# A change to a kernel

A Trainium2 kernel in raw Bass. Each change is traced through the code before it is run; then its result is given, and at the end why.

## The inputs

From the reference program:

~~~python
D_MODEL = 1024
BATCH = 1
SEQ = 256
DEPTH = 4
N_MIXERS = 3
EPS = 1e-6
D_FF = -(-8 * D_MODEL // (3 * 256)) * 256
FOURIER_GROUP = 128
N_FOURIER_GROUPS = D_MODEL // FOURIER_GROUP
S5_GROUP = 16
S5_GROUPS = D_MODEL // S5_GROUP
S5_STATE = 64
S5_DT_MIN = 1e-3
S5_DT_MAX = 1e-1
HEAD_DIM = 64
HEADS_PER_GROUP = D_MODEL // HEAD_DIM
DILATED_GROUPS = ((128, 1), (512, 4), (2048, 16))
N_ATTN_GROUPS = len(DILATED_GROUPS)
N_ATTN_HEADS = N_ATTN_GROUPS * HEADS_PER_GROUP
QKV_WIDTH = N_ATTN_GROUPS * 3 * HEADS_PER_GROUP * HEAD_DIM
ATTN_OUT = HEADS_PER_GROUP * HEAD_DIM
NUM_BUCKETS = 32
MAX_DISTANCE = 1024
N_LAYERS_A = (DEPTH + 2) // 3
N_LAYERS_B = (DEPTH + 1) // 3
N_LAYERS_C = DEPTH // 3
DEPTH_2 = 2
SSD_HEADS = 16
SSD_HEAD_DIM = 64
D_SSD = SSD_HEADS * SSD_HEAD_DIM
SSD_GROUPS = 2
SSD_STATE = 128
SSD_CONV = 4
SSD_CHUNK = 256
CONV_DIM = D_SSD + 2 * SSD_GROUPS * SSD_STATE
ATT_HEADS = 8
ATT_HEAD_DIM = 128
D_ATT = ATT_HEADS * ATT_HEAD_DIM
IDX_HEADS = 8
def setup_inputs(seed=0):
    out = dict(first_inputs(seed))
    for name, value in second_inputs(seed + 1).items():
        if name != "x":
            out[name + "_2"] = value
    return out
def setup_inputs(seed=0):
    import zlib
    import numpy as np
    out = dict(_drawn_inputs(seed))
    spreads = {}
    factors = {'s5_lambda_re': 34.821,
     'attn_q_gain': 4.033,
     'attn_k_gain': 4.183,
     'norm_ffn1_2': 5.644,
     'norm_mix_2': 2.824,
     'conv_b_2': 11.276,
     'ssd_norm_2': 19.682,
     'norm_ffn2_2': 7.997,
     'final_norm_2': 8.055,
     'd_skip_2': 8.0}
    for name, (base, spread) in spreads.items():
        noise = np.random.default_rng([zlib.crc32(name.encode()), seed]).standard_normal(out[name].shape)
        drawn = base * np.exp(spread * noise) if base else spread * noise
        out[name] = jnp.asarray(drawn.astype(out[name].dtype))
    for name, factor in factors.items():
        out[name] = (out[name] * factor).astype(out[name].dtype)
    return out
~~~

## The kernel

This version passes the check below. Parts that the changes do not touch are left out, as marked.

~~~python
import itertools
from contextlib import ExitStack
import numpy as np
import concourse.bass as bass
from concourse import mybir
from concourse.alu_op_type import AluOpType as ALU
F32 = mybir.dt.float32
F32R = mybir.dt.float32r
ACT = mybir.ActivationFunctionType
AX = mybir.AxisListType
P = 128
D = 1024
S = 256
# ... lines 14 to 28 left out
HEADS = 16
E = 64
GROUPS = ((128, 1), (512, 4), (2048, 16))
NG = len(GROUPS)
BUCKETS = 32
MAX_DISTANCE = 1024
HB = 4
SSD_H = 16
SSD_P = 64
SSD_G = 2
# ... lines 39 to 45 left out
ROPE_D = P // 4
# ... lines 47 to 95 left out
def build(nc, A, out, stop=None):
# ... lines 97 to 99 left out
    for n, (st, after) in enumerate(zip(stages, stages[1:] + [{}])):
# ... lines 101 to 103 left out
    with ExitStack() as ctx:
        def sb(name, shape, dt=F32):
            return ctx.enter_context(nc.sbuf_tensor(name, shape, dt))
        def sem(name):
            return ctx.enter_context(nc.semaphore(name))
# ... lines 109 to 116 left out
        eps = sb("eps", [P, 1])
# ... lines 118 to 126 left out
        ident = sb("ident", [P, P])
        rope = sb("rope", [P, 4, S])
        arena = sb("arena", [P, 20672])
        psum = ctx.enter_context(nc.psum_tensor("psum", [P, 8, 512], F32))
        bank = [psum[:, i, :] for i in range(8)]
# ... lines 132 to 190 left out
        e_loaded = sem("e_loaded")
        e_made = sem("e_made")
        e_stored = sem("e_stored")
        qk_sq_ready = sem("qk_sq_ready")
# ... lines 195 to 200 stand in the diff
        bias_loaded = [sem(f"bias_loaded{i}") for i in range(3)]
        sc_ready = sem("sc_ready")
        sc_biased = sem("sc_biased")
        max_ready = sem("max_ready")
# ... lines 205 to 209 left out
        pt_copied = sem("pt_copied")
        o_ready = sem("o_ready")
        o_copied = sem("o_copied")
# ... lines 213 to 283 left out
        NC = 8
# ... lines 285 to 287 left out
            def take(cls, n):
                cls.at += n
                return arena[:, cls.at - n:cls.at]
# ... lines 291 to 338 left out
        def s5_table(r, ahead, d, f):
            c0 = f * NC + d * NC // 2
            cols = slice(c0, c0 + NC // 2)
            if d == 0:
                tab = s5.pow[:, r, ahead:ahead + S5_T, cols]
            else:
                tab = s5.pow[:, r, S5_T - 1 + ahead:(ahead - 1 if ahead else None):-1, cols]
            return tab.rearrange("p k c -> p c k").unsqueeze(3).to_broadcast([P, NC // 2, S5_T, S5_P])
        def s5_over_rows(v, d, f):
            c0 = f * NC + d * NC // 2
            return v[:, c0:c0 + NC // 2, :].unsqueeze(2).to_broadcast([P, NC // 2, S5_T, S5_P])
        def s5_part(v, d):
            return v[:, d * NC // 2:(d + 1) * NC // 2, :].rearrange("p c (k m) -> p c k m", k=S5_T)
        assert all(d % 2 == 0 for _, d in GROUPS[1:]) and GROUPS[0][1] == 1
        UNITS = 2 * HB
# ... lines 354 to 361 stand in the diff
                return []
            more = PANELS - UNITS
            p = (hb + 1) * PANELS
            return list(range(p, p + more + 1)) if s == 0 else [p + more + s]
        def da_panel(p):
            hb, i = divmod(p, PANELS)
            return hb, i, hb * QK + i if i < QK else hb * NG + i - QK
        class da:
            at = 0
            @classmethod
            def take(cls, n):
                cls.at += n
                return arena[:, cls.at - n:cls.at]
# ... lines 375 to 381 stand in the diff
        da.bias = da.take(3 * NG * S).rearrange("p (b g k) -> p b g k", b=3, g=NG)
        da.pair_ones = da.take(P)
        da.gain = da.take(2 * NG)
        n_units = HEADS * 2
        da.stat = da.take(4 * n_units).rearrange("p (r u) -> p r u", r=4)
        e_at, e_w = 9 * S, 2 * S
        da.rel = arena[0:BUCKETS, e_at:e_at + NG * HEADS]
        e_at += NG * HEADS
        da.onehot = arena[0:BUCKETS, e_at:e_at + e_w]
        da.mask = arena[0:NG * HEADS, e_at + e_w:e_at + 2 * e_w]
        da.e = arena[0:NG * HEADS, e_at + 2 * e_w:e_at + 3 * e_w]
        assert e_at + 3 * e_w <= 4096
        e_dram = nc.dram_tensor("bias_by_distance", (NG * HEADS, 2 * S), F32, kind="Internal").ap()
# ... lines 395 to 398 left out
            def take(cls, n):
                cls.at += n
                assert cls.at <= arena.shape[1], cls.at
                return arena[:, cls.at - n:cls.at]
# ... lines 403 to 415 left out
        mx.col = mx.take(CONV_T * (CONV + 1) + KT + KT + 3)
        mx.convw = mx.col[:, 0:CONV_T * CONV].rearrange("p (c k) -> p c k", c=CONV_T)
# ... lines 418 to 439 left out
        mx.at = qi_at
# ... lines 441 to 444 left out
        mx.at = raw_at
        mx.yatt = mx.take(KT * S).rearrange("p (c s) -> p c s", c=KT)
        mx.pt = mx.take(2 * S).rearrange("p (b s) -> p b s", b=2)
# ... lines 448 to 454 left out
        RELUS = 8
# ... lines 456 to 472 left out
        def _(sp):
            sp.dma_start(x[:, :, :], A["x"].rearrange("(c p) t -> p c t", p=P)).then_inc(x_loaded, 16)
            sp.dma_start(gains[:, :], A["gains"]).then_inc(const_loaded, 16)
            sp.dma_start(ident[:, :], A["ident"]).then_inc(const_loaded, 16)
            sp.dma_start(s5.par, A["s5_lam"].rearrange("p (r c) -> p r c", r=3)).then_inc(const_loaded, 16)
            for n in range(SLOTS):
                sp.dma_start(raw[:, n, :], A["panels"][n]).then_inc(panel_loaded[n], 16)
# ... lines 480 to 484 left out
            def panel_rounds(first, count):
                with sp.Fori(0, count) as i:
                    for k in range(SLOTS):
                        sp.wait_ge(lo_ready, i * SLOTS + first * SLOTS + k + 1)
                        sp.dma_start(raw[:, k, :], A["panels"][bass.ds(i * SLOTS + (SLOTS + first * SLOTS + k), 1), :, :]
                                     .rearrange("o p n -> p (o n)")).then_inc(panel_loaded[k], 16)
            if any(st["kind"] == "s5" for st in stages):
# ... lines 492 to 494 left out
                for n in range(s5_n0 + 2, s5_n0 + 5):
# ... lines 496 to 502 left out
                    sp.dma_start(raw[:, n % SLOTS, :], A["panels"][n]).then_inc(panel_loaded[n % SLOTS], 16)
# ... lines 504 to 506 left out
            for n in range(SLOTS * (rounds + 1), n_panels + 1):
                sp.wait_ge(lo_ready, n - SLOTS + 1)
                sp.dma_start(raw[:, n % SLOTS, :], A["panels"][n]).then_inc(panel_loaded[n % SLOTS], 16)
# ... lines 510 to 520 left out
        def _(pool):
            pool.memset(ones[:, :], 1.0).then_inc(const_set, 1)
            pool.memset(eps[:, :], EPS).then_inc(const_set, 1)
            pool.memset(eps_head[:, :], E * EPS).then_inc(const_set, 1)
# ... lines 525 to 530 left out
            def dilated_mixer(st):
                pool.wait_ge(x_ready, st["xr"])
                pool.dma_start(da.pair_ones, A["pair_ones"]).then_inc(e_loaded, 16)
                pool.dma_start(da.gain, A["qk_gain"]).then_inc(e_loaded, 16)
                if mixes:
# ... lines 536 to 542 stand in the diff
                    pool.dma_start(da.bias[:, u % 3], src).then_inc(bias_loaded[u % 3], 16)
                if mixes:
                    rope_cosines()
            n_prep = 0
            def then(*ins):
                nonlocal n_prep
                for q in ins:
# ... lines 550 to 552 left out
            def s5_prepare():
# ... lines 554 to 575 left out
                for k in (1, 2, 4):
                    f0, f1 = (p[:, r, k].unsqueeze(1).to_broadcast([P, k, S5_G]) for r in range(2))
# ... lines 578 to 624 left out
            def mix_loads(st):
                pool.wait_ge(x_ready, st["xr"])
                i = st["i"]
                pool.dma_start(mx.col, A["mix_col"][i]).then_inc(mix_loaded, 16)
# ... lines 629 to 634 left out
            def turn_heads(st):
# ... lines 636 to 639 left out
                for r in range(KT):
# ... lines 641 to 645 left out
                    for half in range(2):
                        rows = [slice(m * ROPE_D // 2, (m + 1) * ROPE_D // 2) for m in (half, 1 - half)]
                        pool.dma_start(swap[rows[0]], part[rows[1]]).then_inc(halves_swapped, 16)
# ... lines 649 to 655 left out
            def s5_mixer(st):
# ... lines 657 to 665 left out
                for n, f in enumerate(W_POOL):
                    if n:
                        pool.wait_ge(s5_wp_ready, n)
                    for d in range(2):
# ... lines 670 to 679 left out
                        ins = pool.tensor_tensor(w_im, w_im, tmp[:, 1], ALU.subtract)
# ... lines 681 to 697 left out
        def _(a):
# ... lines 699 to 712 left out
            def norm(st):
                n = st["norm"]
                a.wait_ge(x_loaded, 16)
                if st["late"]:
# ... lines 717 to 719 left out
                    for b in range(4):
# ... lines 721 to 723 left out
                        for c in (2 * b, 2 * b + 1):
                            ins = a.activation(h_hi[:, c], x[:, c], ACT.Copy, scale=gains[:, n * KT + c:n * KT + c + 1])
# ... lines 726 to 798 left out
            def s5_mixer(st):
                def factors(f):
                    if f == 1:
                        a.wait_ge(lo_ready, st["n0"] + 2)
                    for q in range(4):
                        n = s5_use("T", f) + q
                        a.wait_ge(s5_fill, n + 1)
                        a.activation(s5.win[f % 2][:, 4 * q:4 * q + 4, :], s5_bank(n)[:, :].rearrange(
                            "p (m q) -> p m q", m=4), ACT.Copy).then_inc(s5_evac, 1)
                def lags(f):
                    n = s5_use("K", f)
                    a.wait_ge(s5_fill, n + 1)
                    a.activation(s5.kc, s5_bank(n)[:, 0:LAGS * S5_P], ACT.Copy).then_inc(s5_evac, 1)
                def toeplitz(f):
                    for q in range(2):
                        n = s5_use("C", f) + q
                        a.wait_ge(s5_fill, n + 1)
                        a.activation(s5.tc[:, :, 4 * q:4 * q + 4, :].rearrange("p g i m -> p i g m"), s5_bank(n)[:, :].rearrange(
                            "p (i g m) -> p i g m", i=4, g=KT), ACT.Copy).then_inc(s5_evac, 1)
                def inputs(f):
                    n = s5_use("I", f)
                    a.wait_ge(s5_fill, n + 1)
                    a.activation(s5.z[:, :, f * NC:(f + 1) * NC, :], s5_bank(n)[:, :].rearrange(
                        "p (r c k) -> p r c k", r=2, c=NC), ACT.Copy).then_inc(s5_evac, 1)
# ... lines 823 to 829 left out
                for b in (0, 2):
                    a.activation(s5.u[:, b].rearrange("p g f c -> p (g f c)"), bank[b][:, :], ACT.Copy).then_inc(s5_u_copied, 1)
# ... lines 832 to 838 left out
                for b in range(2):
                    a.activation(s5.zbd[:, b].rearrange("p r c n -> p (r c) n"), zeros[:, 0:2 * S5_C].bitcast(F32).unsqueeze(
                        1).to_broadcast([P, 2 * NC, 2 * S5_C]), ACT.Copy).then_inc(s5_zeroed, 1)
                for f in range(KT):
                    a.activation(h[:, f], h[:, f], ACT.Copy, scale=s5.d[:, f:f + 1]).then_inc(s5_hd_ready, 1)
# ... lines 844 to 846 left out
                for n, f in enumerate(W_ORDER):
                    if n >= 2:
                        a.wait_ge(s5_out_ready, n - 1)
                    for d in range(2):
                        for e in range(2):
# ... lines 852 to 854 left out
                            a.activation(s5.zbd[half, n % 2, :, 4 * d:4 * d + 4, at:at + S5_C - 1],
                                         z[:, :, :, 0:S5_C - 1] if d == 0 else z[:, :, :, S5_C - 2::-1],
                                         ACT.Copy).then_inc(s5_spread, 1)
                for b in range(4):
# ... lines 859 to 861 left out
                    a.activation(h_hi[:, 2 * b:2 * b + 2, :], h[:, 2 * b:2 * b + 2, :], ACT.Copy).then_inc(s5_g_hi_ready, 1)
# ... lines 863 to 870 left out
            def dilated_mixer(st):
                n0 = st["n0"]
                def evacuate(p):
                    hb, i, c = da_panel(p)
                    b = bank[p % 3]
                    a.wait_ge(panel_done, n0 + p + 1)
                    if i < QK:
                        if c >= 2:
                            a.wait_ge(qk_ss_ready, c - 1)
                        a.activation(da.sq[:, c % 2], b[:, :], ACT.Square).then_inc(qk_sq_ready, 1)
                        if hb >= 2:
                            a.wait_ge(sc_ready, UNITS * (hb - 1))
                        g, which = i // 2, i % 2
                        a.activation(da.qk[:, hb % 2, which, g], b[:, :].rearrange("p (m n) -> p m n", m=2), ACT.Copy,
                                     scale=da.gain[:, which * NG + g:which * NG + g + 1]).then_inc(qk_copied, 1)
                    else:
                        if hb >= 2:
                            a.wait_ge(o_ready, UNITS * (hb - 1))
                        a.activation(da.v[:, hb % 2, i - QK], b[:, :].rearrange("p (m n) -> p m n", m=2),
                                     ACT.Copy).then_inc(v_copied, 1)
                    if i % 2 == 0 and 2 <= i <= QK:
                        c, g = hb * QK + i - 2, i // 2 - 1
# ... lines 893 to 903 stand in the diff
                    a.activation(da.sc[:, u % 3], da.sc[:, u % 3], ACT.Exp, bias=da.stat[:, 1, u:u + 1],
                                 accum_out=da.stat[:, 2, u:u + 1]).then_inc(p_ready, 1)
                def copy_p(u):
                    a.wait_ge(pt_ready, u + 1)
                    if u >= 2:
# ... lines 909 to 918 stand in the diff
                a.wait_ge(e_loaded, 16 * 5)
                for p in range(PANELS):
                    split(n0 + p + 2)
                    evacuate(p)
                last = n_units - UNITS
                for u in range(last):
                    panels = da_panels(u)
                    if u:
                        copy_p(u - 1)
                    split(n0 + panels[0] + 2)
                    exp(u)
                    evacuate(panels[0])
# ... lines 931 to 951 stand in the diff
                for p in range(37, 40):
                    split(n0 + p + 2)
            def rope_sines():
# ... lines 955 to 960 left out
            def mixer(st):
# ... lines 962 to 968 left out
                def keep(dst, p, func=ACT.Copy):
# ... lines 970 to 974 left out
                def relus(us):
                    for u in us:
# ... lines 977 to 981 left out
                        a.activation(mx.relu[:, u % RELUS, 0:keys], bank[4 + u % 4][:, 0:keys], ACT.Relu,
                                     scale=E ** -0.5).then_inc(relu_ready, 1)
                def copy_xt(qs):
                    for q in qs:
                        a.wait_ge(xt_ready, 4 * i + q + 1)
                        a.activation(mx.xt[:, :, q * 2 * P:(q + 1) * 2 * P], bank[5 + q % 2][:, :].rearrange(
                            "p (t n) -> p t n", t=2), ACT.Copy).then_inc(xt_copied, 1)
# ... lines 989 to 993 left out
                def copy_p(u):
                    n, keys = units * i + u, (u % 2 + 1) * P
                    a.wait_ge(att_pt_ready, n + 1)
                    if u >= 2:
                        a.wait_ge(att_o_ready, n - 1)
                    a.activation(mx.pt[:, u % 2, 0:keys], bank[6][:, 0:keys], ACT.Copy).then_inc(att_pt_copied, 1)
                def copy_o(u):
                    head, qt = u // 2, u % 2
                    a.wait_ge(att_o_ready, units * i + u + 1)
                    a.activation(mx.yatt[:, head, qt * P:(qt + 1) * P], bank[7][:, u % 2 * P:(u % 2 + 1) * P],
                                 ACT.Copy).then_inc(att_o_copied, 1)
                def upper_ssd(bs):
                    for b in bs:
                        a.wait_ge(y_normed, 4 * i + b + 1)
                        a.activation(out_pair((h_hi, act_hi), False, b), mx.y[:, 2 * b:2 * b + 2, :],
                                     ACT.Copy).then_inc(y_hi_ready, 1)
                def upper_att(bs):
                    for b in bs:
                        a.wait_ge(att_o_copied, units * i + 4 * (b + 1))
                        a.activation(out_pair((h_hi, act_hi), True, b), mx.yatt[:, 2 * b:2 * b + 2, :],
                                     ACT.Copy).then_inc(att_hi_ready, 1)
# ... lines 1015 to 1021 left out
                a.activation(mx.dt[0], b[0:SSD_H, S:2 * S], ACT.Copy).then_inc(mix_copied, 1)
# ... lines 1023 to 1027 left out
                for p in range(XBC, Q):
# ... lines 1029 to 1034 left out
                    if p == XBC:
                        a.wait_ge(tok_ready, i + 1)
                        a.activation(mx.tok, bank[7][:, 0:2 * P].rearrange("p (t n) -> p t n", t=2), ACT.Copy).then_inc(tok_copied, 1)
                        a.activation(pick_head, ident[0:SSD_H, 0:SSD_H], ACT.Copy)
                        a.activation(cs_hi, mx.small[0:SSD_H, :], ACT.Copy).then_inc(cs_hi_ready, 1)
# ... lines 1040 to 1069 left out
                for p in range(Z + 3, OUT_ATT):
# ... lines 1071 to 1078 left out
                    if p == V + 1:
                        a.wait_ge(yss_ready, i + 1)
                        a.activation(mx.rms, bank[(Z + 2) % PROJ_BANKS][:, :].rearrange("p (g s) -> p g s", g=2), ACT.Sqrt,
                                     bias=eps[:, 0:1], scale=SSD_G / D).then_inc(yrms_ready, 1)
# ... lines 1083 to 1118 left out
        def _(v):
# ... lines 1120 to 1126 left out
            def late_lo(st, b):
                n = st["norm"]
                v.wait_ge(h_hi_ready, 4 * st["hs"] + b + 1)
                for c in (2 * b, 2 * b + 1):
                    ins = v.scalar_tensor_tensor(h_lo[:, c], x[:, c], gains[:, n * KT + c:n * KT + c + 1],
                                                 h_hi[:, c].bitcast(F32), ALU.mult, ALU.subtract)
                ins.then_inc(h_lo_ready, 1)
            def norm(st):
# ... lines 1135 to 1150 left out
                for b in range(5):
                    if b < 4:
                        for c in (2 * b, 2 * b + 1):
                            ins = v.scalar_tensor_tensor(h[:, c, :], x[:, c, :], gains[:, n * KT + c:n * KT + c + 1],
# ... lines 1155 to 1253 left out
            def s5_product(out_, m, k, f, ahead, sem_part, sem_done, n):
                if n:
                    v.wait_ge(sem_done, n)
                for d in range(2):
# ... lines 1258 to 1272 left out
                    ins = v.tensor_tensor(im, im, tmp[:, 1], ALU.add if k > 0 else ALU.subtract)
                    ins.then_inc(sem_part if d == 0 else sem_done, 1)
# ... lines 1275 to 1290 left out
            def s5_mixer(st):
# ... lines 1292 to 1315 left out
                for k in range(1, S5_C - 1):
# ... lines 1317 to 1322 left out
                    ins = v.tensor_tensor(z1, z1, m2, ALU.add)
                    ins.then_inc(s5_step, 1)
# ... lines 1325 to 1334 left out
                for half in range(2):
                    if half:
                        copy_y(2)
                    tiles = slice(4 * half, 4 * half + 4)
# ... lines 1339 to 1362 left out
            def dilated_mixer(st):
                n0 = st["n0"]
                def scale_due(p):
                    hb, i, _ = da_panel(p)
# ... lines 1367 to 1388 stand in the diff
                    for g, tile in enumerate(tiles):
                        cols = slice(at, at + tile.shape[1] * P)
                        at = cols.stop
                        ins = v.scalar_tensor_tensor(da.sc[:, u % 3, cols].rearrange("p (z j) -> p z j", j=P),
                                                     da_bank(u)[:, cols].rearrange("p (z j) -> p z j", j=P),
                                                     da.rq[:, hb % 2, g, m, qt, e:e + 1], tile, ALU.mult, ALU.add)
                    ins.then_inc(sc_biased, 1)
                    v.wait_ge(sc_biased, u + 1)
# ... lines 1397 to 1400 left out
                def scale_p(u):
                    v.wait_ge(p_ready, u + 1)
                    v.reciprocal(da.stat[:, 3, u:u + 1], da.stat[:, 2, u:u + 1]).then_inc(rden_ready, 1)
                    v.wait_ge(rden_ready, u + 1)
                    v.tensor_scalar(da.sc[:, u % 3], da.sc[:, u % 3], da.stat[:, 3, u:u + 1], None,
                                    ALU.mult).then_inc(p_scaled, 1)
                def lower(b):
                    v.wait_ge(o_hi_ready, b + 1)
# ... lines 1409 to 1424 stand in the diff
                split(n0 + 38)
                for u in range(last + 1, n_units + 1):
                    if u < n_units:
                        bias(u)
                    scale_p(u - 1)
                    if u - last <= BLOCKS - 1:
                        lower(u - last - 1)
                lower(BLOCKS - 1)
# ... lines 1433 to 1436 left out
            def mixer(st):
                nonlocal n_steps
                i, n0 = st["i"], st["n0"]
                def then(*ins):
                    nonlocal n_steps
                    for q in ins:
# ... lines 1443 to 1471 left out
                def add_scores(us):
                    for u in us:
# ... lines 1474 to 1477 left out
                        if hd == 0:
                            v.wait_ge(mix_step, n_steps)
                            ins = ts(sco, mx.relu[:, u % RELUS, 0:keys], mx.wi[:, qt, hd:hd + 1], None, ALU.mult)
                        else:
                            v.wait_ge(idx_added, n)
                            ins = stt(sco, mx.relu[:, u % RELUS, 0:keys], mx.wi[:, qt, hd:hd + 1], sco, ALU.mult, ALU.add)
                        ins.then_inc(idx_added, 1)
# ... lines 1485 to 1648 left out
        def _(t):
# ... lines 1650 to 1742 left out
            def s5_mixer(st):
                half = [slice(0, S5_N), slice(S5_N, P)]
                def take(n):
                    if n == 3:
                        t.wait_ge(rms_ready, st["hn"] + 1)
                    if n >= 4:
                        t.wait_ge(s5_evac, n - 3)
                    return s5_bank(n)
                def factors(f):
                    t.wait_ge(s5_v_ready, f + 1)
                    for q in range(4):
                        to = take(s5_use("T", f) + q)
# ... lines 1755 to 1758 left out
                def lags(f):
                    to = take(s5_use("K", f))
                    t.wait_ge(s5_cbd_loaded[f % 2], 16 * (f // 2 + 1))
                    for d in (1, 0):
                        at = 0 if d else (S5_T - 1) * S5_P
                        for r in range(2):
                            for pair in range(4):
                                rows = slice(pair * 2 * S5_P, (pair + 1) * 2 * S5_P)
# ... lines 1767 to 1771 left out
                def toeplitz(f):
                    t.wait_ge(s5_evac, s5_use("K", f) + 1)
                    for q in range(2):
                        to = take(s5_use("C", f) + q)
# ... lines 1776 to 1779 left out
                def inputs(f):
                    t.wait_ge(s5_evac, s5_use("T", f) + 4)
                    to = take(s5_use("I", f))
# ... lines 1783 to 1796 left out
                def rows_of_u():
                    for g in range(2):
                        for k in range(2):
                            for b in range(4):
                                rows = slice(b * 32, (b + 1) * 32)
# ... lines 1802 to 1822 left out
                def channels_of_y(v):
                    t.wait_ge(s5_y_copied, 2 * v + 2)
                    for k in range(2):
                        for g in range(2):
                            for tb in range(4):
                                rows = slice(tb * 32, (tb + 1) * 32)
                                for b in range(4):
                                    at = k * S + v * P
                                    last = t.matmul(bank[4 + tb][b * 32:(b + 1) * 32, at:at + P],
                                                    s5.pick[rows, k, (1 - g) * S5_P:(3 - g) * S5_P],
                                                    s5.y[rows, 4 * v:4 * v + 4, 2 * b + g, :],
# ... lines 1834 to 1864 left out
                    for k in range(KT):
                        last = mm3(o[:, m * COLS:(m + 1) * COLS], (h_hi[:, k, tokens[m]], h_lo[:, k, tokens[m]]),
                                   weights(n, k * COLS, COLS), k == 0, k == KT - 1)
                last.then_inc(panel_done, 1)
# ... lines 1869 to 1912 stand in the diff
                        t.wait_ge(pt_copied, u)
                    for i in range(4):
# ... lines 1915 to 1931 stand in the diff
                    for c in tiles:
                        for m in range(2):
                            last = mm3(bank[k][:, m * S:(m + 1) * S], weights(n0 + 36 + k, c * COLS + m * P),
                                       (h_hi[:, c], h_lo[:, c]), c + m == 0, c == KT - 1)
                        if k == 3 and c in (1, 3, 5):
                            last.then_inc(h_free, 1)
                    if tiles[-1] == KT - 1:
                        last.then_inc(panel_done, 1)
                t.wait_ge(rms_ready, st["hn"] + 1)
                t.wait_ge(e_loaded, 16 * 5)
# ... lines 1942 to 1966 stand in the diff
            def mixer(st):
                i, n0 = st["i"], st["n0"]
                units = 2 * ATT_H
                def arrive(p):
                    if p >= PROJ_BANKS:
                        t.wait_ge(mix_copied, OUT_SSD * i + p - PROJ_BANKS + 1)
                    if p >= V:
                        project_tokens(n0 + p, bank[p % PROJ_BANKS], (slice(0, P), slice(P, S)))
# ... lines 1975 to 1989 left out
                def sums(j):
                    for e in range(2):
                        n = SSD_H * i + 2 * j + e
                        if j:
                            t.wait_ge(decay_arg, n - 1)
                        head = pick_head[:, 2 * j + e:2 * j + e + 1].to_broadcast([SSD_H, P])
                        t.matmul(bank[4 + e][:, 0:S], head, cs_hi, start=True, stop=False)
                        t.matmul(bank[4 + e][:, 0:S], head, cs_lo, start=False, stop=True).then_inc(cs_ready, 1)
# ... lines 1998 to 2009 left out
                def scores(u):
                    hd, qt = divmod(u, 2)
                    t.wait_ge(heads_turned, KT * i + 4 + hd // 2 + 1)
                    if u >= 2:
                        t.wait_ge(att_biased, units * i + u - 1)
                    t.matmul(bank[4 + u % 2][:, 0:(qt + 1) * P], mx.q[:, hd, qt * P:(qt + 1) * P],
                             mx.k[:, hd, 0:(qt + 1) * P], start=True, stop=True).then_inc(att_sc_ready, 1)
# ... lines 2017 to 2024 left out
                def out_(u):
                    hd, qt = divmod(u, 2)
                    t.wait_ge(mix_copied, OUT_SSD * i + V + hd // 2 + 1)
                    t.wait_ge(att_pt_copied, units * i + u + 1)
                    if u:
                        t.wait_ge(att_o_copied, units * i + u)
                    for k in range(qt + 1):
                        last = t.matmul(bank[7][:, u % 2 * P:(u % 2 + 1) * P], mx.v[:, k, hd * P:(hd + 1) * P],
                                        mx.pt[:, u % 2, k * P:(k + 1) * P], start=(k == 0), stop=(k == qt))
                    last.then_inc(att_o_ready, 1)
# ... lines 2035 to 2043 left out
                for p in range(XBC + 1, Q):
# ... lines 2045 to 2048 left out
                    for u in range(4 * (p - Q + 4), 4 * (p - Q + 5)) if p >= Q - 4 else ():
                        qt, hd = divmod(u, IDX_H)
                        rows = slice(hd % 2 * E, hd % 2 * E + E)
                        if u >= 4:
                            t.wait_ge(relu_ready, 2 * IDX_H * i + u - 3)
                        t.matmul(bank[4 + u % 4][:, 0:(qt + 1) * P], mx.qi[rows, hd // 2, qt * P:(qt + 1) * P],
                                 mx.ki[rows, 0:(qt + 1) * P], start=True, stop=True).then_inc(idx_ready, 1)
# ... lines 2056 to 2146 left out
def lay_out(inp):
    x = np.asarray(inp["x"])[0]
    a = {"x": np.ascontiguousarray(x.T)}
    panels = []
    rows = []
# ... lines 2152 to 2165 left out
    cols = []
# ... lines 2167 to 2251 left out
def kernel(**inputs):
    import concourse.bacc as bacc
    from concourse.bass_utils import run_bass_kernel_spmd
    data, panels = lay_out({name: np.asarray(value) for name, value in inputs.items()})
# ... lines 2256 to 2264 left out
~~~

## The check

Each version is built for the chip and then run in the instruction-level simulator with its race detector on. The run must end, and the outputs must be finite and agree with the reference within bounds. A version can fail by a data race, a semaphore race, a deadlock, NaN or inf, wrong values, a read of memory that it has not written, or a refusal by the build. The simulator fills memory that was never written with NaN and refuses most reads of bytes that still belong to an earlier tile.

## Change 1, to the kernel above

~~~diff
--- before.py
+++ after.py
@@ -195,6 +195,7 @@
         qk_ss_ready = sem("qk_ss_ready")
         qk_rms_ready = sem("qk_rms_ready")
         qk_rstd_ready = sem("qk_rstd_ready")
+        qk_wide_ready = sem("qk_wide_ready")
         qk_copied = sem("qk_copied")
         qk_ready = sem("qk_ready")
         v_copied = sem("v_copied")
@@ -354,8 +355,11 @@
         QK = 2 * NG
         PANELS = 3 * NG
         BLOCKS = HEADS // HB
+        def da_unit(u):
+            hb, m, qt, e = u // UNITS, u // 4 % 2, u // 2 % 2, u % 2
+            return hb, hb * HB + 2 * m + e, m, e, qt
         def da_bank(u):
-            return bank[3] if u >= (BLOCKS - 1) * UNITS and u % 2 else bank[4]
+            return bank[3 if u % 2 else 4]
         def da_panels(u):
             hb, s = divmod(u, UNITS)
             if hb + 1 == BLOCKS:
@@ -375,7 +379,8 @@
         da.qk = da.take(2 * 2 * NG * 2 * S).rearrange("p (b w g m s) -> p b w g m s", b=2, w=2, g=NG, m=2)
         da.v = da.take(2 * NG * 2 * S).rearrange("p (b g m s) -> p b g m s", b=2, g=NG, m=2)
         da.sq = da.take(2 * 2 * S).rearrange("p (b n) -> p b n", b=2)
-        da.rs = da.take(2 * 2 * S).rearrange("p (b n) -> p b n", b=2)
+        da.rk = da.take(2 * UNITS).rearrange("p (b n) -> p b n", b=2)
+        da.take(2 * 2 * S - 2 * UNITS)
         da.rq = da.take(2 * NG * UNITS).rearrange("p (b g m t e) -> p b g m t e", b=2, g=NG, m=2, t=2)
         da.sc = da.take(3 * 2 * S).rearrange("p (b n) -> p b n", b=3)
         da.pt = da.take(2 * 2 * S).rearrange("p (b n) -> p b n", b=2)
@@ -536,7 +541,7 @@
                     rope_angles()
                 pool.wait_ge(e_stored, 16)
                 for u in range(n_units):
-                    head, qt = u // 2, u % 2
+                    _, head, _, _, qt = da_unit(u)
                     if u >= 3:
                         pool.wait_ge(sc_biased, u - 2)
                     src = bass.AP(e_dram.tensor, head * 2 * S + qt, [[2, P], [HEADS * 2 * S, NG], [1, S]])
@@ -893,11 +898,11 @@
                         a.wait_ge(qk_ss_ready, c + 2)
                         if hb >= 2:
                             a.wait_ge(sc_biased, UNITS * (hb - 1))
-                        a.activation(da.rq[:, hb % 2, g].rearrange("p m t e -> p (m t e)"), bank[3][:, 0:UNITS], ACT.Sqrt,
+                        a.activation(da.rq[:, hb % 2, g].rearrange("p m t e -> p (m t e)"), bank[(p - 1) % 3][:, 0:UNITS], ACT.Sqrt,
                                      bias=eps_head[:, 0:1]).then_inc(qk_rms_ready, 1)
                         if c >= 4:
                             a.wait_ge(qk_ready, c - 2)
-                        a.activation(da.rs[:, c // 2 % 2], bank[5][:, :], ACT.Sqrt, bias=eps[:, 0:1],
+                        a.activation(da.rk[:, c // 2 % 2], bank[(p - 1) % 3][:, UNITS:2 * UNITS], ACT.Sqrt, bias=eps[:, 0:1],
                                      scale=1.0 / E).then_inc(qk_rms_ready, 1)
                 def exp(u):
                     a.wait_ge(neg_ready, u + 1)
@@ -909,10 +914,9 @@
                         a.wait_ge(o_ready, u - 1)
                     a.activation(da.pt[:, u % 2], bank[6][:, :], ACT.Copy).then_inc(pt_copied, 1)
                 def copy_o(u):
-                    head, qt = u // 2, u % 2
-                    rows = slice(head % 2 * E, head % 2 * E + E)
-                    a.wait_ge(o_ready, u + 1)
-                    a.activation(h[rows, head // 2, qt::2], bank[7][rows, 0:P], ACT.Copy).then_inc(o_copied, 1)
+                    _, head, _, _, qt = da_unit(u)
+                    a.wait_ge(o_ready, u + 2)
+                    a.activation(h[:, head // 2, qt::2], bank[7][:, 0:P], ACT.Copy).then_inc(o_copied, 2)
                 def upper(b):
                     a.wait_ge(o_copied, UNITS * (b + 1))
                     a.activation(h_hi[:, 2 * b:2 * b + 2, :], h[:, 2 * b:2 * b + 2, :], ACT.Copy).then_inc(o_hi_ready, 1)
@@ -931,21 +935,21 @@
                     for p in panels[1:]:
                         split(n0 + p + 2)
                         evacuate(p)
-                    if u:
-                        copy_o(u - 1)
+                    if u and u % 2 == 0:
+                        copy_o(u - 2)
                 copy_p(last - 1)
                 split(n0 + 38)
                 exp(last)
-                copy_o(last - 1)
+                copy_o(last - 2)
                 for b in range(BLOCKS - 1):
                     upper(b)
-                for u in range(last + 1, n_units + 2):
+                for u in range(last + 1, n_units + 1):
                     if u < n_units:
                         exp(u)
-                    if u - 1 < n_units:
-                        copy_p(u - 1)
-                    if u - 2 >= last:
-                        copy_o(u - 2)
+                    copy_p(u - 1)
+                    if u - 3 >= last and (u - 3) % 2 == 0:
+                        copy_o(u - 3)
+                copy_o(n_units - 2)
                 upper(BLOCKS - 1)
                 if mixes:
                     rope_sines()
@@ -1367,22 +1371,30 @@
                     if i % 2 == 0 or not 3 <= i <= QK + 1:
                         return
                     g, c = (i - 3) // 2, hb * QK + i - 3
-                    rq, rs, k = da.rq[:, hb % 2, g], da.rs[:, c // 2 % 2], da.qk[:, hb % 2, 1, g]
+                    rq, rk = da.rq[:, hb % 2, g], da.rk[:, c // 2 % 2]
                     v.wait_ge(qk_rms_ready, c + 2)
                     v.reciprocal(rq, rq).then_inc(qk_ready, 1)
-                    v.reciprocal(rs, rs).then_inc(qk_rstd_ready, 1)
-                    v.wait_ge(qk_rstd_ready, c // 2 + 1)
+                    v.reciprocal(rk, rk).then_inc(qk_rstd_ready, 1)
+                def scale_k(p):
+                    hb, i, _ = da_panel(p)
+                    if i % 2 or not 4 <= i <= QK + 2:
+                        return
+                    g, c = (i - 4) // 2, hb * QK + i - 4
+                    k = da.qk[:, hb % 2, 1, g].rearrange("p m (j z) -> p m z j", z=2)
+                    v.wait_ge(qk_wide_ready, c // 2 + 1)
                     v.wait_ge(qk_copied, c + 2)
-                    v.tensor_tensor(k, k, rs.rearrange("p (m n) -> p m n", m=2), ALU.mult).then_inc(qk_ready, 1)
+                    for m in range(2):
+                        ins = v.tensor_tensor(k[:, m], k[:, m], bank[5][:, m * S:(m + 1) * S].rearrange(
+                            "p (z j) -> p z j", z=2), ALU.mult)
+                    ins.then_inc(qk_ready, 1)
                 def bias(u):
-                    qt = u % 2
+                    hb, _, m, e, qt = da_unit(u)
                     v.wait_ge(sc_ready, u + 1)
                     v.wait_ge(bias_loaded[u % 3], 16 * (u // 3 + 1))
                     if u >= 3:
                         v.wait_ge(pt_ready, u - 2)
                     if u % UNITS == 0:
                         v.wait_ge(qk_ready, QK * (u // UNITS + 1))
-                    hb, m, e = u // UNITS, u // 4 % 2, u // 2 % 2
                     tiles = [da.bias[:, u % 3, 0, ::-1].rearrange("p (j z) -> p z j", z=2)]
                     tiles += [da.bias[:, u % 3, g:g + 1, S - 1 - qt::-2] for g in range(1, NG)]
                     at = 0
@@ -1409,16 +1421,19 @@
                     v.tensor_tensor(h_lo[:, 2 * b:2 * b + 2, :], h[:, 2 * b:2 * b + 2, :],
                                     h_hi[:, 2 * b:2 * b + 2, :].bitcast(F32), ALU.subtract).then_inc(o_lo_ready, 1)
                 for p in range(PANELS):
+                    scale_k(p)
                     split(n0 + p + 2)
                     scale_due(p)
                 last = n_units - UNITS
                 for u in range(last):
+                    panels = da_panels(u)
+                    scale_k(panels[0])
                     bias(u)
-                    panels = da_panels(u)
                     split(n0 + panels[0] + 2)
                     scale_p(u)
                     scale_due(panels[0])
                     for p in panels[1:]:
+                        scale_k(p)
                         split(n0 + p + 2)
                         scale_due(p)
                 bias(last)
@@ -1869,44 +1884,63 @@
             def dilated_mixer(st):
                 n0 = st["n0"]
                 alone = n_units - UNITS
-                def sums(c):
-                    t.wait_ge(qk_sq_ready, c + 1)
-                    if c >= 2:
-                        t.wait_ge(qk_rms_ready, c - 1)
-                    if c % 2 == 0:
+                def sums(p, c):
+                    t.wait_ge(qk_sq_ready, c + 2)
+                    t.wait_ge(qk_copied, c + 2)
+                    for w in range(2):
                         for m in range(2):
                             for qt in range(2):
-                                at = (2 * m + qt) * 2
-                                last = t.matmul(bank[3][:, at:at + 2], da.sq[:, 0, m * S + qt:(m + 1) * S:2],
-                                                da.pair_ones[:, 0:P:E], start=True, stop=True)
-                    else:
-                        last = t.matmul(bank[5][:, :], da.pair_ones, da.sq[:, 1], start=True, stop=True)
-                    last.then_inc(qk_ss_ready, 1)
+                                at = w * UNITS + (2 * m + qt) * 2
+                                for up in range(2):
+                                    first = m * S + qt + up * P
+                                    last = t.matmul(bank[(p - 1) % 3][up * E:(up + 1) * E, at:at + 2],
+                                                    da.sq[:, w, first:first + P - 1:2], da.pair_ones[:, 0:P:E],
+                                                    start=True, stop=True)
+                        last.then_inc(qk_ss_ready, 1)
+                def widen(c):
+                    t.wait_ge(qk_rstd_ready, c // 2 + 1)
+                    if c >= 2:
+                        t.wait_ge(qk_ready, c)
+                    for m in range(2):
+                        for qt in range(2):
+                            at = m * S + qt * P
+                            for e in range(2):
+                                col = (2 * m + qt) * 2 + e
+                                last = t.matmul(bank[5][e * E:(e + 1) * E, at:at + P],
+                                                da.rk[:, c // 2 % 2, col:col + 1].to_broadcast([P, E]), ident[:, :],
+                                                start=True, stop=True)
+                    last.then_inc(qk_wide_ready, 1)
                 def panel(p):
                     hb, i, _ = da_panel(p)
                     if p >= 3:
                         _, i3, c3 = da_panel(p - 3)
                         t.wait_ge(qk_copied if i3 < QK else v_copied, c3 + 1)
+                        if i3 < QK and i3 % 2:
+                            t.wait_ge(qk_rms_ready, c3 + 1)
                     o = bank[p % 3]
                     if i < QK:
                         project(n0 + p, 0, o=o, parts=None if p else (h_lo_ready, 4 * st["hs"]))
                     else:
                         project_tokens(n0 + p, o, (slice(0, S, 2), slice(1, S, 2)))
-                    if 1 <= i <= QK:
-                        sums(hb * QK + i - 1)
+                    if i % 2 == 0 and 2 <= i <= QK:
+                        sums(p, hb * QK + i - 2)
+                    if i % 2 and 3 <= i <= QK + 1:
+                        widen(hb * QK + i - 3)
                 def scores(u):
-                    hb, head, qt = u // UNITS, u // 2, u % 2
-                    m, rows = head // 2 % 2, slice(head % 2 * E, head % 2 * E + E)
+                    hb, _, m, _, qt = da_unit(u)
                     t.wait_ge(qk_ready, QK * (hb + 1))
                     if u:
-                        t.wait_ge(sc_biased, u if u <= alone + 1 else u - 1)
-                    q, k = da.qk[rows, hb % 2, 0, :, m], da.qk[rows, hb % 2, 1, :, m]
-                    t.matmul(da_bank(u)[:, 0:S].rearrange("p (z j) -> p z j", z=2), q[:, 0, qt::2],
-                             k[:, 0, :].rearrange("p (j z) -> p z j", z=2), start=True, stop=True)
-                    for g in range(1, NG):
-                        last = t.matmul(da_bank(u)[:, S + (g - 1) * P:S + g * P], q[:, g, qt::2], k[:, g, qt::2],
-                                        start=True, stop=True)
-                    last.then_inc(sc_ready, 1)
+                        t.wait_ge(sc_biased, u)
+                    for g in range(NG):
+                        for e in range(2):
+                            rows = slice(e * E, e * E + E)
+                            q, k = da.qk[rows, hb % 2, 0, g, m], da.qk[rows, hb % 2, 1, g, m]
+                            to = da_bank(u + e)[:, S + (g - 1) * P:S + g * P] if g else \
+                                da_bank(u + e)[:, 0:S].rearrange("p (z j) -> p z j", z=2)
+                            last = t.matmul(to, q[:, qt::2], k[:, qt::2] if g else k.rearrange("p (j z) -> p z j", z=2),
+                                            start=True, stop=True)
+                            if g == NG - 1:
+                                last.then_inc(sc_ready, 1)
                 def values(u):
                     t.wait_ge(p_scaled, u + 1)
                     if u:
@@ -1915,17 +1949,18 @@
                         last = t.transpose(bank[6][:, i * P:(i + 1) * P], da.sc[:, u % 3, i * P:(i + 1) * P], ident[:, :])
                     last.then_inc(pt_ready, 1)
                 def out_(u):
-                    hb, head, qt = u // UNITS, u // 2, u % 2
-                    rows = slice(head % 2 * E, head % 2 * E + E)
-                    cols = slice(head % HB * E, head % HB * E + E)
-                    t.wait_ge(pt_copied, u + 1)
+                    hb, _, m, _, qt = da_unit(u)
+                    t.wait_ge(pt_copied, u + 2)
                     t.wait_ge(v_copied, NG * (hb + 1))
                     if u:
                         t.wait_ge(o_copied, u)
                     for i, (g, parity) in enumerate(((0, 0), (0, 1), (1, qt), (2, qt))):
-                        last = t.matmul(bank[7][rows, 0:P], da.v[:, hb % 2, g, parity, cols],
-                                        da.pt[:, u % 2, i * P:(i + 1) * P], start=(i == 0), stop=(i == 3))
-                    last.then_inc(o_ready, 1)
+                        for e in range(2):
+                            rows, cols = slice(e * E, e * E + E), slice((2 * m + e) * E, (2 * m + e + 1) * E)
+                            last = t.matmul(bank[7][rows, 0:P], da.v[:, hb % 2, g, parity, cols],
+                                            da.pt[:, (u + e) % 2, i * P:(i + 1) * P], start=(i == 0), stop=(i == 3))
+                            if i == 3:
+                                last.then_inc(o_ready, 1)
                 def output(k, tiles):
                     t.wait_ge(lo_ready, n0 + 36 + k + 1)
                     t.wait_ge(o_lo_ready, (tiles[-1] + 2) // 2)
@@ -1942,25 +1977,24 @@
                 for p in range(PANELS):
                     panel(p)
                 for u in range(alone):
-                    scores(u)
+                    if u % 2 == 0:
+                        scores(u)
                     for p in da_panels(u):
                         panel(p)
-                    if u:
-                        out_(u - 1)
+                    if u and u % 2 == 0:
+                        out_(u - 2)
                     values(u)
                 scores(alone)
-                out_(alone - 1)
-                scores(alone + 1)
                 early = list(range(KT - 2))
                 for u in range(alone, n_units):
-                    if u + 2 < n_units:
-                        scores(u + 2)
+                    if u % 2 == 0:
+                        out_(u - 2)
+                        if u + 2 < n_units:
+                            scores(u + 2)
+                    elif u > alone + 1:
+                        output((u - alone) // 2 - 1, early)
                     values(u)
-                    if u > alone:
-                        out_(u - 1)
-                    if u - alone in (2, 4, 6):
-                        output((u - alone) // 2 - 1, early)
-                out_(n_units - 1)
+                out_(n_units - 2)
                 for k in range(3):
                     output(k, [KT - 2, KT - 1])
                 output(3, early + [KT - 2, KT - 1])
~~~

### Trace

1. The diff in order.
 - New semaphore `qk_wide_ready`.
 - `da_unit` reorders units to (m, qt, e). `da_bank` alternates bank 4 (even) and bank 3 (odd).
 - `da.rs` (2×512 columns) becomes `da.rk` (2×8) plus filler.
 - Pool takes its head and qt from `da_unit`.
 - ACT: both Sqrts read `bank[(p - 1) % 3]`. `copy_o` handles a pair and adds 2 to `o_copied`. The tail is rescheduled.
 - Vector: `scale_due` loses the k product, and `scale_k` reads bank 5.
 - Tensor: `sums` moves to bank (p-1)%3, `widen` fills bank 5, an extra wait enters `panel`, and `scores`/`out_` are paired. The loops change.

2. Space and names. `da.take(2 * UNITS)` plus `da.take(2 * 2 * S - 2 * UNITS)` is 16 + 1008 = 1024 columns, as before, so later offsets stand. `UNITS` is defined before use.

3. Index map. For u=5: hb=0, m=1, qt=0, e=1, head 3. Units 0..7 cover m, qt and e once each. `copy_o` with even u writes tile head//2 = 2hb+m on all 128 partitions. `out_` puts head 2m+e at rows e*64, with v columns (2m+e)*64. Pool's bias source uses the same head and qt, and `da.rq[..., m, qt, e]` matches. The map is consistent.

4. `sums(p, c)` values. Column `w*8 + (2m+qt)*2` holds two values, one per head, through `da.pair_ones[:, 0:P:E]`. For m=1, qt=1, up=1, first=385 and the slice 385:512:2 has 64 entries, filling partitions 64..127. All 16 columns of 128 partitions are written before ACT reads 0:8 and 8:16. Each matmul is its own start/stop group, so clearing bits harms no open sum.

5. Does `sums` collide with evacuation of bank (p-1)%3? At p=2, bank 1 held panel 1. `t.wait_ge(qk_copied, c + 2)` =2 means Square and Copy are both done there, Copy following Square on ACT's FIFO. ACT then waits `qk_ss_ready` c+2=2; the increment sits inside `for w`, so two arrive. Panel 4 reuses bank 1 under `qk_copied` ≥2 and `qk_rms_ready` ≥ c3+1 = 2, which is both Sqrts. At p=33 (i=6) bank 2 is next used by panel 35, with i3=5 odd and the wait present. Closed on both sides.

6. `da.sq` reuse: c=2 waits `qk_ss_ready` ≥1 (slot 0 read), c=3 waits ≥2. `sums(2, 0)` follows panel 2's projection and needs only evacuations 0 and 1, so no cycle forms there.

7. `widen(c)` values. With lhsT = `da.rk` column broadcast [128,64] and rhs = ident, output row e*64+r, column n is rk[n]; it lands at m*256+qt*128+n. `scale_k` views k as (j z)->z j, token 2n+z, with z=qt. Layout agrees. The scale 1/64 and eps are those of the old rstd. The product reads one PSUM and one SBUF operand, which the Trainium skill's PSUM page permits for VectorE. A broadcast stationary operand also appears in `pick_head...to_broadcast`.

8. Is bank 5 or `da.rk` overwritten early? Vector's order is due at i=3 (qk_ready 1), scale_k at i=4 (2), due at i=5 (3), then 4, 5, 6, so the count per pair is unchanged. `widen(2)` waits `qk_ready` 2, after scale_k(0) read bank 5. ACT for c=4 waits `qk_ready` 2 before reusing slot 0, and that increment follows widen(0) through `qk_wide_ready`. Closed.

9. Can `widen` deadlock? Panel 3's widen waits for `qk_rstd_ready` from `scale_due(3)`, which follows `split(n0+5)` and ACT's evacuate(2). Panel 3's `panel_done` is raised inside the projection, before the widen. In block 1, p=12 (u=2): Vector does bias(2), split, scale_p(2), then due. These need scores(2), issued before the panel, exp(2), and copy_p(1) after values(1) of step 1. At u=6 the same holds with values(5). The body of `split` is left out; its visible neighbours form no cycle.

10. Paired `scores`. Scores(2) waits `sc_biased` 2, so banks 4 and 3 are both drained. The e=0 matmuls use row tile 0 into bank 4, e=1 row tile 64 into bank 3. The Trainium skill's PSUM page makes different row tiles in one bank a collision; here the banks differ. bias(u) may start while e=1 is still writing, again in another bank. Reuse of `da.qk` at hb=2 waits `sc_ready` 8, all of block 0.

11. Paired `out_`. e=0 and e=1 share bank 7 but write quadrants 0-1 and 2-3, so interleaved `start` flags clear separate zero regions. copy_p(2) waits `o_ready` 1, raised on the last matmul reading pt slot 0; copy_p(3) waits 2. out_(2) waits `o_copied` 2, the whole of copy_o(0). V reuse at hb=2 waits `o_ready` 8, met by out_(6) at step 8 before panel 14's evacuation matters.

12. Is an increment of 2 legal? The Trainium skill lists compute semaphores as incremented by 1, in a general list that does not explain a refusal. Every wait on `o_copied` (even u, 8*(b+1)) is met at 2-steps, so the counts fit; only the builder's acceptance is unprinted, a small residue.

13. The tail. `last`=24. ACT: copy_p(23), exp(24), copy_o(22), upper 0-2; then copy_o(24), (26), (28) at u=27, 29, 31, and copy_o(30) last. Tensor u=24: out_(22) needs `pt_copied` 24 and `o_copied` 22, present; scores(26) needs bias(25), whose `pt_ready` 23 came from values(22). u=26: out_(24) needs copy_p(25), which follows exp(26), fed by bias(26). u=27: output(0) needs `o_lo_ready` 3, from lower(2) at Vector u=27 after scale_p(26), which needs only exp(26). u=31: values(31) waits for scale_p(31) at Vector u=32. out_(30) needs `pt_copied` 32, whose copy_p(31) needs `o_ready` 30, from out_(28). No cycle.

14. output(3) writes bank 3, also the odd score bank. It follows out_(30), whose `pt_copied` 32 implies bias(31) read bank 3. Outputs 0-2 use banks 0-2 after `o_lo_ready` 3, hence after all evacuations. Closed.

15. Weighing: every changed access has a matching wait, the values map correctly, and the pairing leaves no circular wait. The riskiest new access is `sums` writing into a projection bank, closed by `t.wait_ge(qk_copied, c + 2)` and `t.wait_ge(qk_rms_ready, c3 + 1)`. What remains is the increment of 2 and unprinted lines. A pass is the forecast.

Verdict before the run: it passes the check (chance of passing: 86 in 100).

### Result

The version passed the check. It also gave the right result on a Trainium2 chip.

## Why change 1 passed

A near version failed with a data race:

~~~text
PsumBankConflict: PSUM bank conflict (core 0): PE WRITE(psum) and the earlier Activation READ(psum) both use PSUM bank 7, partitions 0-31, and nothing orders them: the earlier instruction is Activation instruction #321 and engine PE is only synchronized with Activation instructions through #320.
Prior Instruction I-1139 : ACT Activation out=[dt.float32@arena_set+10240:[[20672, 128], [1, 8]]] in=[dt.float32@psum_set+3848:[[4096, 128], [1, 8]], dt.float32@eps_set:[[1, 128], [1, 1]], 0.015625, 0] func=ActivationFunctionType.Sqrt  update:S[qk_rms_ready]++1
[cut]
~~~

From that version to this one:

~~~diff
--- before.py
+++ after.py
@@ -899,9 +899,9 @@
                         if hb >= 2:
                             a.wait_ge(sc_biased, UNITS * (hb - 1))
-                        a.activation(da.rq[:, hb % 2, g].rearrange("p m t e -> p (m t e)"), bank[7][:, S:S + UNITS], ACT.Sqrt,
+                        a.activation(da.rq[:, hb % 2, g].rearrange("p m t e -> p (m t e)"), bank[(p - 1) % 3][:, 0:UNITS], ACT.Sqrt,
                                      bias=eps_head[:, 0:1]).then_inc(qk_rms_ready, 1)
                         if c >= 4:
                             a.wait_ge(qk_ready, c - 2)
-                        a.activation(da.rk[:, c // 2 % 2], bank[7][:, S + UNITS:S + 2 * UNITS], ACT.Sqrt, bias=eps[:, 0:1],
+                        a.activation(da.rk[:, c // 2 % 2], bank[(p - 1) % 3][:, UNITS:2 * UNITS], ACT.Sqrt, bias=eps[:, 0:1],
                                      scale=1.0 / E).then_inc(qk_rms_ready, 1)
                 def exp(u):
@@ -1885,16 +1885,17 @@
                 n0 = st["n0"]
                 alone = n_units - UNITS
-                def sums(c):
-                    t.wait_ge(qk_sq_ready, c + 1)
-                    if c >= 2:
-                        t.wait_ge(qk_rms_ready, c - 1)
-                    for m in range(2):
-                        for qt in range(2):
-                            at = S + c % 2 * UNITS + (2 * m + qt) * 2
-                            for up in range(2):
-                                first = m * S + qt + up * P
-                                last = t.matmul(bank[7][up * E:(up + 1) * E, at:at + 2], da.sq[:, c % 2, first:first + P - 1:2],
-                                                da.pair_ones[:, 0:P:E], start=True, stop=True)
-                    last.then_inc(qk_ss_ready, 1)
+                def sums(p, c):
+                    t.wait_ge(qk_sq_ready, c + 2)
+                    t.wait_ge(qk_copied, c + 2)
+                    for w in range(2):
+                        for m in range(2):
+                            for qt in range(2):
+                                at = w * UNITS + (2 * m + qt) * 2
+                                for up in range(2):
+                                    first = m * S + qt + up * P
+                                    last = t.matmul(bank[(p - 1) % 3][up * E:(up + 1) * E, at:at + 2],
+                                                    da.sq[:, w, first:first + P - 1:2], da.pair_ones[:, 0:P:E],
+                                                    start=True, stop=True)
+                        last.then_inc(qk_ss_ready, 1)
                 def widen(c):
                     t.wait_ge(qk_rstd_ready, c // 2 + 1)
@@ -1915,4 +1916,6 @@
                         _, i3, c3 = da_panel(p - 3)
                         t.wait_ge(qk_copied if i3 < QK else v_copied, c3 + 1)
+                        if i3 < QK and i3 % 2:
+                            t.wait_ge(qk_rms_ready, c3 + 1)
                     o = bank[p % 3]
                     if i < QK:
@@ -1920,6 +1923,6 @@
                     else:
                         project_tokens(n0 + p, o, (slice(0, S, 2), slice(1, S, 2)))
-                    if 1 <= i <= QK:
-                        sums(hb * QK + i - 1)
+                    if i % 2 == 0 and 2 <= i <= QK:
+                        sums(p, hb * QK + i - 2)
                     if i % 2 and 3 <= i <= QK + 1:
                         widen(hb * QK + i - 3)
~~~

The easiest break is the few columns of sums that ACT's two Sqrts read. The PSUM page says TensorE writing and ScalarE reading one bank and quadrant at once is a collision, whatever the columns.

In the near version all sums went to `bank[7]`, and `sums(c)` waited only `t.wait_ge(qk_rms_ready, c - 1)`. For c=2 that is 1: the first Sqrt done, the second not. The message fits: instruction #321 is the Sqrt with scale 0.015625, reading offset 3848 = 7·512 + 256 + 8, and PE is synchronized only through #320. Its output at 10240 is slot 0 of `da.rk`. The PE writer is not named; `sums(2)` is likely.

Here both sums of a pair go to `bank[(p - 1) % 3]`, after `t.wait_ge(qk_copied, c + 2)` has drained the projection. The next TensorE writer is panel p+2. For p=2 that is panel 4 in bank 1, with c3=1, and the added `t.wait_ge(qk_rms_ready, c3 + 1)` asks for 2, both Sqrts.

The `da.sq` slots are safe too: `sums` takes both after `qk_sq_ready` c+2, and the next Squares wait on `qk_ss_ready`.

The trace in hindsight. The forecast was right. Step 5 decided it: `qk_copied` before the sums, and `qk_rms_ready` at 2 before panel 4 reuses bank 1; its p=33 to 35 case recounts correctly.

Step 11 is false in "before panel 14's evacuation matters". Panel 14 is block 1, i=5, a q/k panel. The first hb=2 value panel is 24 (18+6), issued at u=13; `out_(6)` at u=8 still supplies its `o_ready` 8.

Step 9 rested on the left-out body of `split`, and step 12 left the increment of 2 on `o_copied` open. The pass settles that the build accepts that increment and that no deadlock stopped this run; the chip run gave the right result as well.

To carry over. When small results move into a PSUM bank that the tensor engine reuses, check that its next write there waits for the last of the reads, counting each increment, since a wait one short leaves the final read unordered.
